# A change to a kernel

A Trainium2 kernel in raw Bass. Each change is traced through the code before it is run; then its result is given, and at the end why.

## The inputs

From the reference program:

~~~python
D_MODEL = 1024
BATCH = 1
SEQ = 512
DEPTH = 1
N_HEADS = 8
HEAD_DIM = 64
ATTN_WIDTH = N_HEADS * HEAD_DIM
KV_LATENT = 128
IDX_HEADS = 4
IDX_DIM = 32
TOPK_MAX = 256
Q_BLOCK = 128
ATTN_SCALE = HEAD_DIM ** -0.5
IDX_W_SCALE = (IDX_HEADS ** -0.5) * (IDX_DIM ** -0.5)
POOL_WINDOWS = (2, 4, 8, 16)
POOL_GROUPS = 4
POOL_GROUP_DIM = 128
POOL_WIDTH = POOL_GROUPS * POOL_GROUP_DIM
N_EXPERTS = 32
TOP_K = 4
D_FF = D_MODEL // 2
MOE_BLOCK = 512
SWIGLU_LIMIT = 7.0
SWIGLU_ALPHA = 1.702
RMS_EPS = 1e-6
COL_WIDTHS = (ATTN_WIDTH, KV_LATENT, IDX_HEADS * IDX_DIM, IDX_DIM, IDX_HEADS, POOL_WIDTH, D_MODEL, D_MODEL)
IN_WIDTH = sum(COL_WIDTHS)
SPLIT_OFFSETS = tuple(int(v) for v in np.cumsum(COL_WIDTHS)[:-1])
kernel_name = 'hybrid_dsa_pool_moe_adaln'
_drawn_inputs = setup_inputs
def setup_inputs(seed: int = 0) -> dict:
    key = jax.random.key(seed)
    ks = jax.random.split(key, 24)
    f32 = jnp.float32
    nrm = lambda k, shp, s: jax.random.normal(k, shp, f32) * s
    D = D_MODEL
    return {
        'x': nrm(ks[0], (BATCH, SEQ, D), 1.0),
        'c': nrm(ks[1], (BATCH, D), 1.0),
        'norm1_g': 1.0 + nrm(ks[2], (DEPTH, D), 0.05),
        'norm2_g': 1.0 + nrm(ks[3], (DEPTH, D), 0.05),
        'w_ada': nrm(ks[4], (DEPTH, D, 6 * D), 0.5 * D ** -0.5),
        'b_ada': nrm(ks[5], (DEPTH, 6 * D), 0.02),
        'w_in': nrm(ks[6], (DEPTH, D, IN_WIDTH), D ** -0.5),
        'kv_norm_g': 1.0 + nrm(ks[7], (DEPTH, KV_LATENT), 0.05),
        'w_uk': nrm(ks[8], (DEPTH, KV_LATENT, N_HEADS, HEAD_DIM), HEAD_DIM ** -0.5),
        'w_uv': nrm(ks[9], (DEPTH, KV_LATENT, N_HEADS, HEAD_DIM), KV_LATENT ** -0.5),
        'w_pool': nrm(ks[10], (DEPTH, POOL_GROUPS, POOL_GROUP_DIM, POOL_GROUP_DIM), POOL_GROUP_DIM ** -0.5),
        'pool_scale': 1.0 + nrm(ks[11], (DEPTH, POOL_WIDTH), 0.1),
        'w_a_up': nrm(ks[12], (DEPTH, ATTN_WIDTH, D), ATTN_WIDTH ** -0.5),
        'w_b_up': nrm(ks[13], (DEPTH, POOL_WIDTH, D), POOL_WIDTH ** -0.5),
        'w_out': nrm(ks[14], (DEPTH, D, D), D ** -0.5),
        'w_router': nrm(ks[15], (DEPTH, D, N_EXPERTS), D ** -0.5),
        'b_router': nrm(ks[16], (DEPTH, N_EXPERTS), 0.01),
        'w_gu': nrm(ks[17], (DEPTH, N_EXPERTS, D, 2 * D_FF), D ** -0.5),
        'b_gu': nrm(ks[18], (DEPTH, N_EXPERTS, 2 * D_FF), 0.02),
        'w_down': nrm(ks[19], (DEPTH, N_EXPERTS, D_FF, D), D_FF ** -0.5),
        'b_down': nrm(ks[20], (DEPTH, N_EXPERTS, D), 0.02),
        'final_g': 1.0 + nrm(ks[21], (D,), 0.05),
    }
def setup_inputs(seed=0):
    import zlib
    import numpy as np
    out = dict(_drawn_inputs(seed))
    spreads = {}
    factors = {'norm1_g': 2.991,
     'kv_norm_g': 4.879,
     'b_router': 11.006,
     'b_gu': 8.0,
     'b_down': 23.288,
     'norm2_g': 2.769}
    for name, (base, spread) in spreads.items():
        noise = np.random.default_rng([zlib.crc32(name.encode()), seed]).standard_normal(out[name].shape)
        drawn = base * np.exp(spread * noise) if base else spread * noise
        out[name] = __import__('jax').numpy.asarray(drawn.astype(out[name].dtype))
    for name, factor in factors.items():
        out[name] = (out[name] * factor).astype(out[name].dtype)
    return out
~~~

## The kernel

This version passes the check below. Parts that the changes do not touch are left out, as marked.

~~~python
import math
from contextlib import ExitStack
import concourse.bass as bass
from concourse import mybir
from concourse.alu_op_type import AluOpType as ALU
F32 = mybir.dt.float32
BF16 = mybir.dt.bfloat16
F32R = mybir.dt.float32r
U32 = mybir.dt.uint32
ACT = mybir.ActivationFunctionType
AX = mybir.AxisListType
P = 128
T, D = 512, 1024
C = T // P
KD = D // P
H, HD = 8, 64
# ... lines 17 to 23 left out
NE, TOPK, DFF = 32, 4, 512
KF = DFF // P
# ... lines 26 to 31 left out
COL_POOL = COL_TOK + TOKW
COL_GA = COL_POOL + PW
COL_GB = COL_GA + D
MASKED = -1e38
TAKEN = -3e38
HIDDEN = -1e30
NOWHERE = 4096.0
SLOTS = 96
NQ = 4
QW = D // NQ
# ... lines 42 to 49 stand in the diff
          slots=SLOTS):
    ctx = ExitStack()
    with ctx:
        def sb(name, shape, dt=F32):
            return ctx.enter_context(nc.sbuf_tensor(name, shape, dt))
        def sem(name):
            return ctx.enter_context(nc.semaphore(name))
        h2_dram = nc.dram_tensor("h2_rows", (T, D), F32).ap()
        y_dram = nc.dram_tensor("moe_rows", (T, D), F32).ap()
        ada_dram = nc.dram_tensor("ada_rows", (4, D), F32).ap()
# ... lines 60 to 62 left out
        small = sb("small", [P, 2048])
        apad = sb("apad", [P, PG, PAD + T])
        latent = sb("latent", [P, 2048])
        T3 = latent[:, 0:3 * T].rearrange("p (a t) -> p a t", a=3)
        ckv = latent[:, 3 * T:2048].rearrange("p (c l) -> p c l", c=C)
        wi = sb("wi", [P, C, IH])
        uvp = sb("uvp", [P, H, P])
        maskb = sb("maskb", [P, 1280])
# ... lines 71 to 101 left out
        sel3 = sb("sel3", [3 * NE, NE], BF16)
        WC = sb("WC", [P, NE])
        chosen = sb("chosen", [3 * NE, 2], BF16)
# ... lines 105 to 108 left out
        ps = ctx.enter_context(nc.psum_tensor("ps", [P, 8, CH], F32))
# ... lines 110 to 116 left out
        X = sb("X", [P, C, D])
# ... lines 118 to 128 left out
        h2 = [X[:, ch, :] for ch in range(C - 1)] + [apad_flat[:, PG * (PAD + T) - D:PG * (PAD + T)]]
# ... lines 130 to 142 left out
        ada_half = [small[0:97:32, 0:512], small[0:97:32, 1536:2048]]
# ... lines 144 to 147 left out
        uk = small[:, 0:512]
        ukT = area_b[:, 512:1024].rearrange("p (i t) -> p i t", i=4)
        wpool = small[:, 1536:2048].rearrange("p (g d) -> p g d", g=PG)
        relu = small[:, 512:1536].rearrange("p (i s) -> p i s", i=2)
        score = small[:, 0:512]
        bias_of = [maskb[:, 64 * ch * (ch + 1):64 * ch * (ch + 1) + P * (ch + 1)] for ch in range(C)]
# ... lines 154 to 166 left out
              for at in (2048, 4096)]
        b3 = maskb[0:3 * NE, 0:512].bitcast(BF16)
        braw = latent[0:3 * NE, 0:2 * T]
        bres = uvp[0:3 * NE, :, :].rearrange("p a t -> p (a t)")
        XG = apad_flat[:, 0:2 * SG * QW].rearrange("p (b g n) -> p b g n", b=2, g=SG)
        staged = [latent[:, 0:2 * T], n2b]
        xgT = [t.rearrange("p (k s) -> p k s", k=KD) for t in (mix[:, 0:KD * slots], natural[:, 0:KD * slots])]
        Y = mix[:, 1024:3072].rearrange("p (b d) -> p b d", b=2)
        up1, th, av = (t.rearrange("p (c q) -> p c q", c=3) for t in
# ... lines 176 to 182 stand in the diff
        combine = late[:, 0, :]
        place31 = late[0:slots, 1, 0:C]
        bdn = Y[P - NE:P, 1, :]
        fgb = late[:, 2:4, :].rearrange("p a t -> p (a t)")
        def ada_piece(j):
            return w_ada[0, :, j * CH:(j + 1) * CH].rearrange("(p k) n -> p k n", k=KD)
        def in_piece(at, width):
            return w_in[0, :, at:at + width].rearrange("(k p) n -> p k n", p=P)
        PIECES = ([("a", 0, ada_piece(0)), ("a", 2, ada_piece(2)), ("tok", 0, in_piece(COL_TOK, TOKW))]
                  + [("a", 1, ada_piece(1)), ("a", 3, ada_piece(3)), ("q", 0, in_piece(COL_Q, AW))]
                  + [("a", 4, ada_piece(4)), ("a", 5, ada_piece(5)), ("pool", 0, in_piece(COL_POOL, PW))]
                  + [("a", 6, ada_piece(6)), ("gb", 0, in_piece(COL_GB, CH)), ("a", 7, ada_piece(7))]
                  + [("a", 8, ada_piece(8)), ("a", 9, ada_piece(9)), ("gb", 1, in_piece(COL_GB + CH, CH))]
                  + [("a", 10, ada_piece(10)), ("a", 11, ada_piece(11))]
                  + [("wb", 0, w_b_up[0].rearrange("(k p) n -> p k n", p=P))]
                  + [("ga", i, in_piece(COL_GA + i * CH, CH)) for i in range(2)]
                  + [("wa", 0, w_a_up[0].rearrange("(k p) n -> p k n", p=P))]
                  + [("wo", i, w_out[0, :, i * CH:(i + 1) * CH].rearrange("(k p) n -> p k n", p=P))
                     for i in range(2)])
        slot_of = [0, 2, 0, 1, 3, 1] + [2, 0, 1] + [2, 0, 2] + [1, 2, 1] + [2, 2] + [0] + [2, 1] + [0] + [2, 1]
        before = [max((m for m in range(n) if slot_of[m] == slot_of[n]), default=None) for n in range(len(PIECES))]
# ... lines 204 to 214 left out
        JOBS = ([("sv", 0, "D")]
                + [("ada", 0, "A")] + [("xT", i, "A") for i in range(8)]
                + [("ada", 2, "A"), ("ada", 1, "A"), ("ada", 3, "A"), ("adac", 0, "D")]
                + [("tok", i, "D") for i in range(C)] + [("uk", 0, "A")] + [("tr", 0, "A"), ("tr", 1, "A")]
# ... lines 219 to 225 left out
        JOBS += [("L", i, "D") for i in range(4)] + [("gb", 0, "A"), ("ada", 7, "A")]
        for g in range(NGR):
# ... lines 228 to 230 left out
            if g < NGR - 1:
                JOBS += [("L", 4 * g + 4 + i, "D") for i in range(4)]
# ... lines 233 to 239 left out
            if g == 1:
                JOBS += [("row", 0, "D")]
            if g < 3:
                JOBS += [("ada", 8 + g, "A")]
        JOBS += [("B", m, "D") for m in range(KD)]
        JOBS += [("row", 1, "D")]
        JOBS += [("ga", 0, "A")]
        for m in range(KD):
            if m < KD - 1:
                JOBS += [("ga", m + 1, "A")]
            JOBS += [("A", m, "D")]
        JOBS += [("out", 2 * ch, "D") for ch in range(C)]
        JOBS += [("out", 2 * ch + 1, "D") for ch in range(C)]
        JOBS += [("h2T", i, "A") for i in range(6)]
        JOBS += [("rout", 0, "A"), ("rout", 1, "A"), ("rout", 2, "A"), ("h2T", 6, "A"), ("h2T", 7, "A"), ("rout", 3, "A"), ("rt", 0, "D"), ("rank", 0, "D"),
                 ("ix", 0, "D"), ("ix", 1, "D")]
        number = {(k, i): n for n, (k, i, _) in enumerate(JOBS)}
        emptied = [sum(1 for j in JOBS[:n + 1] if j[2] == JOBS[n][2]) for n in range(len(JOBS))]
        def bank(kind, i=0):
            return ps[:, (number[kind, i] - len(JOBS)) % 8, :]
# ... lines 260 to 269 left out
        job_done = sem("job_done")
        by_act, by_vec = sem("by_act"), sem("by_vec")
# ... lines 272 to 275 left out
        h2_out, y_begun = [sem("h2_out0"), sem("h2_out1")], [sem(f"y_begun{i}") for i in range(C)]
# ... lines 277 to 284 left out
        select_ok = sem("select_ok")
        max_ok, exp_ok, prob_ok = sem("max_ok"), sem("exp_ok"), sem("prob_ok")
        ss3_ok, h2_ok = sem("ss3_ok"), sem("h2_ok")
        nm_ok, ex_ok, wt_ok = sem("nm_ok"), sem("ex_ok"), sem("wt_ok")
        tok_ok, facts_ok, val_ok, rep_ok = sem("tok_ok"), sem("facts_ok"), sem("val_ok"), sem("rep_ok")
        staged_ok = sem("staged_ok")
        pool_steps, dve_steps = sem("pool_steps"), sem("dve_steps")
        up_ok, prod_ok = sem("up_ok"), sem("prod_ok")
        mask_ok, oh_ok, oh_used, idx_ok = sem("mask_ok"), sem("oh_ok"), sem("oh_used"), sem("idx_ok")
# ... lines 294 to 301 stand in the diff
        first_x_ok, xg_ok = sem("first_x_ok"), sem("xg_ok")
        actT_ok, y_ok = sem("actT_ok"), sem("y_ok")
        y_added = sem("y_added")
        narrow_done, y_left_ok, ov_nd = sem("narrow_done"), sem("y_left_ok"), sem("ov_nd")
        res_of = [sem(f"res{i}_of") for i in range(1, C)]
        bent_ok, res0_ok = sem("bent_ok"), sem("res0_ok")
        ov_go, ov_w, ov_oh, ov_ix, ov_idx, ov_xg = (sem("ov_" + n) for n in
                                                    ("go", "w", "oh", "ix", "idx", "xg"))
        ov_ch, ov_xt, ov_gu, ov_gt, ov_th, ov_av = (sem("ov_" + n) for n in
                                                    ("ch", "xt", "gu", "gt", "th", "av"))
        ov_at, ov_dn, ov_y, ov_add = (sem("ov_" + n) for n in ("at", "dn", "y", "add"))
        ov_rk, ov_i1, ov_up, ov_val, ov_rep = (sem("ov_" + n) for n in ("rk", "i1", "up", "val", "rep"))
        OVER = (T - 1) // slots
        moe_done, bd_ok, bd_in, fg_in = sem("moe_done"), sem("bd_ok"), sem("bd_in"), sem("fg_in")
        wtT_done, wtT_ok, yb_done = sem("wtT_done"), sem("wtT_ok"), sem("yb_done")
        place_ok, onehot_ok = sem("place_ok"), sem("onehot_ok")
        x2_ok, ss4_ok, res_ok, out_done = sem("x2_ok"), sem("ss4_ok"), sem("res_ok"), sem("out_done")
        def rows(dram):
            return dram.rearrange("(c p) d -> p c d", p=P)
        def spread(row, n=D):
# ... lines 322 to 349 stand in the diff
        BLOCKS = [(kind, m) for kind, count in (("q", 4), ("pool", PG), ("gb", KD), ("ga", KD)) for m in range(count)]
        block_no = {kb: n for n, kb in enumerate(BLOCKS)}
        turns = [(j[0], j[1]) for j in JOBS if (j[0], j[1]) in block_no or j[0] in ("B", "A")]
        turns += [("merged", k) for k in range(KD)]
        turn_no = {kb: n for n, kb in enumerate(turns)}
        wb_flat = wb_hl[:, :, :, :, :].rearrange("p b a k n -> p b a (k n)")
        def merged_part(k, a):
            return wb_flat[:, buffer_of(("merged", k)), a, 0:T]
        def w_out_part(k, a):
            return wb_flat[:, buffer_of(("merged", k)), a, T:T + CH]
        def buffer_of(kb):
            return turn_no[kb] % 2
        def buffer_free(eng, kb):
            if turn_no[kb] >= 2:
# ... lines 364 to 366 left out
                else:
                    eng.wait_ge(job_done, number[kind, m] + 1)
# ... lines 369 to 377 left out
        def _(sp):
            sp.dma_start(cnd[:, 0, :], c[0, :].rearrange("(p k) -> p k", k=KD)).then_inc(c_in, 16)
            sp.dma_start(X[:, :, :], rows(x[0])).then_inc(x_in, 16)
            sp.dma_start(sv[0:16, :], b_ada[0, 0:2 * D].rearrange("(r n) -> r n", n=P)).then_inc(sv_in, 16)
            sp.dma_start(sv[16:24, :], norm1_g[0].rearrange("(r n) -> r n", n=P)).then_inc(sv_in, 16)
            sp.dma_start(sv[24:28, :], pool_scale[0].rearrange("(r n) -> r n", n=P)).then_inc(sv_in, 16)
            def used(n):
                kind, i, _ = PIECES[n]
                if kind == "a":
                    sp.wait_ge(job_done, number["ada", i] + 1)
# ... lines 388 to 391 left out
                else:
                    sp.wait_ge(job_done, number[LAST_JOB[kind, i]] + 1)
            for n, (kind, i, src) in enumerate(PIECES):
                if before[n] is not None:
                    used(before[n])
                sp.dma_start(piece(kind, i), src).then_inc(piece_in[slot_of[n]], 16)
                if n == 4:
                    sp.dma_start(kvgb[:, :], spread(kv_norm_g[0], LAT)).then_inc(kvg_in, 16)
                if n == 5:
                    sp.dma_start(wr[:, :, :], w_router[0].rearrange("(p k) n -> p k n", k=KD)).then_inc(wr_in, 16)
                    sp.wait_ge(consts, 1)
                    sp.dma_start(br[0:NE, :], b_router[0].rearrange("(e o) -> e o", o=1)).then_inc(wr_in, 16)
# ... lines 404 to 468 stand in the diff
            for ch in range(C):
                if ch:
                    sp.wait_ge(res_of[ch - 1], 1)
                else:
                    sp.wait_ge(res_ok, 1)
                sp.dma_start(rows(out[0])[:, ch, :], res[:, ch, :]).then_inc(out_done, 16)
            sp.wait_ge(out_done, 16 * C)
        @block.gpsimd
        def _(pool):
# ... lines 478 to 512 left out
            link(nc.gpsimd.memset(sel3[:, :], 0.0))
            for part in range(3):
                link(nc.gpsimd.affine_select(out=sel3[:, :], in_=sel3[:, :], compare_op=ALU.not_equal, fill=1.0,
# ... lines 516 to 541 left out
            for g, w in enumerate(WINDOWS):
                block_low(block_no["pool", g] + 2)
                pool.wait_ge(by_act, emptied[number["pool", g]])
                if g == 0:
                    pool.wait_ge(job_done, number["qlat", H - 1] + 1)
# ... lines 547 to 558 left out
            pool.wait_ge(job_done, number["z", PG - 1] + 1)
            for half in range(2):
                pool.dma_start(ada_half[half],
                               b_ada[0, 2 * D:6 * D].rearrange("(r a n) -> r a n", r=4, a=2)[:, half, :]
# ... lines 563 to 565 left out
            pool.wait_ge(job_done, number["V", C - 1] + 1)
# ... lines 567 to 581 left out
            pool.wait_ge(by_vec, emptied[number["row", 1]])
# ... lines 583 to 590 left out
            pool.wait_ge(job_done, number["A", KD - 1] + 1)
            nc.gpsimd.memset(XG[:, :, :, :], 0.0).then_inc(xg_clear, 1)
            pool.wait_ge(xg_clear, 1)
            def begin_y(ch):
                pool.wait_ge(by_vec, emptied[number["out", 2 * ch + 1]])
                pool.dma_start(rows(y_dram)[:, ch, :], X[:, ch, :]).then_inc(y_begun[ch], 16)
            begin_y(0)
            for ch in range(C):
# ... lines 599 to 601 left out
                if ch >= 2:
                    pool.wait_ge(h2_out[ch % 2], 16)
                nc.gpsimd.tensor_copy(staged[ch % 2].rearrange("p (a k f) -> p k a f", a=NQ, k=KD),
                                      h2[ch].rearrange("p (k a f) -> p k a f", a=NQ, k=KD)).then_inc(staged_ok, 1)
                pool.wait_ge(staged_ok, ch + 1)
                pool.dma_start(rows(h2_dram)[:, ch, :], staged[ch % 2]).then_inc(h2_out[ch % 2], 16)
# ... lines 608 to 612 left out
            def gather(b, which, done):
                for g in range(SG):
                    pool.indirect_dma_start(out=XG[:, b, g, :], out_offset=None, in_=h2_quarters,
                                            in_offset=bass.IndirectOffsetOnAxis(ap=which(g), axis=0),
                                            bounds_check=last_quarter, oob_is_err=False).then_inc(done, 16)
            def scatter(b, which, done):
                pool.indirect_dma_start(out=y_dram, in_=Y[0:slots, b, :], in_offset=None,
                                        out_offset=bass.IndirectOffsetOnAxis(ap=which, axis=0),
                                        bounds_check=last_row, oob_is_err=False,
                                        compute_op=ALU.add).then_inc(done, 16)
# ... lines 623 to 633 left out
            for s_ in h2_out:
# ... lines 635 to 663 left out
            nc.gpsimd.tensor_tensor(attn[:, 0:D], Yin[:, 0, :], fgb, ALU.mult).then_inc(bent_ok, 1)
            pool.wait_ge(bent_ok, 1)
            pool.wait_ge(res0_ok, 1)
            nc.gpsimd.tensor_scalar(res[:, 0, :], attn[:, 0:D], rstd4[:, 0:1], None, ALU.mult).then_inc(res_ok, 1)
        @block.scalar
        def _(act):
# ... lines 670 to 674 left out
            def job(kind, i=0):
                act.wait_ge(job_done, number[kind, i] + 1)
# ... lines 677 to 681 left out
            for ch in range(C):
                link(nc.scalar.activation(xn[:, ch, :], X[:, ch, :], ACT.Square, accum_out=ss[:, ch:ch + 1]))
            nc.scalar.activation(ss, ss, ACT.Sqrt, scale=1.0 / D, bias=eps).then_inc(ss_ok, 1)
            act.wait_ge(rstd_ok, 1)
            for ch in range(C):
                nc.scalar.activation(xn[:, ch, :], X[:, ch, :], ACT.Copy,
# ... lines 688 to 712 left out
            act.wait_ge(job_done, number["ada", 3] + 1)
# ... lines 714 to 770 left out
            for g in range(NGR):
# ... lines 772 to 777 left out
                if g == NGR - 1:
                    act.wait_ge(job_done, number["L", 4 * NGR - 1] + 1)
# ... lines 780 to 806 left out
            act.wait_ge(job_done, number["B", KD - 1] + 1)
# ... lines 808 to 810 left out
            for m in range(KD):
                src = job("ga", m)
                if m >= 2:
                    act.wait_ge(by_vec, emptied[number["A", m - 2]])
# ... lines 815 to 817 left out
            for k in range(KD):
                front_came(act, "wo", 0)
                act.wait_ge(by_vec, emptied[number["A", k]])
# ... lines 821 to 832 left out
            for ch in range(C):
                act.wait_ge(by_vec, emptied[number["out", 2 * ch + 1]])
                link(nc.scalar.activation(sq, X[:, ch, :], ACT.Square, accum_out=ss3[:, ch:ch + 1]))
                nc.scalar.activation(ss3[:, ch:ch + 1], ss3[:, ch:ch + 1], ACT.Sqrt, scale=1.0 / D,
                                     bias=eps).then_inc(ss3_ok, 1)
            for ch in range(C - 1):
                h2T_copy(ch)
            for ch in range(C - 1):
                logits(ch)
            h2T_copy(C - 1)
            logits(C - 1)
            act.wait_ge(nm_ok, 1)
# ... lines 845 to 851 stand in the diff
            for e in range(NE - 1):
                if e:
                    act.wait_ge(av_ok, e)
                gate_sigmoid(e)
            act.wait_ge(wtT_done, 1)
            nc.scalar.activation(combine[P - NE:P, :], ps[P - NE:P, 7, :], ACT.Copy).then_inc(wtT_ok, 1)
            act.wait_ge(av_ok, NE - 1)
            gate_sigmoid(NE - 1)
            most = act.value_load(cmaxi[0:1, 0:1], min_val=0, max_val=T)
            with act.If(most > slots):
                with act.Fori(0, OVER) as r:
                    with act.Fori(0, NE) as e:
                        n = r * NE + e
                        act.wait_ge(ov_ix, n + 1)
                        nc.scalar.activation(chosen[:, 0:1], sel3[:, bass.ds(e, 1)], ACT.Copy).then_inc(ov_ch, 1)
                        act.wait_ge(ov_gu, n + 1)
# ... lines 868 to 870 left out
            for ch in range(C):
                act.wait_ge(x2_ok, ch + 1)
                link(nc.scalar.activation(res[:, ch, :], Yin[:, ch, :], ACT.Square, accum_out=ss4[:, ch:ch + 1]))
                nc.scalar.activation(ss4[:, ch:ch + 1], ss4[:, ch:ch + 1], ACT.Sqrt, scale=1.0 / D,
                                     bias=eps).then_inc(ss4_ok, 1)
        @block.vector
        def _(dve):
# ... lines 878 to 882 left out
            def job(kind, i=0):
                dve.wait_ge(job_done, number[kind, i] + 1)
# ... lines 885 to 894 left out
            v.tensor_copy(svT[:, :], job("sv")[:, 0:28]).then_inc(by_vec, 1)
            def modulation(half, done):
# ... lines 897 to 900 left out
                v.scalar_tensor_tensor(out=A1[:, at], in0=A1[:, at], scalar=1.0, in1=svT[:, 16 + 4 * half:20 + 4 * half],
                                       op0=ALU.add, op1=ALU.mult).then_inc(done, 1)
# ... lines 903 to 911 left out
            dve.wait_ge(by_vec, emptied[number["sv", 0]])
# ... lines 913 to 915 left out
            dve.wait_ge(by_act, emptied[number["xT", 7]])
# ... lines 917 to 919 left out
            modulation(1, by_vec)
            dve.wait_ge(by_vec, emptied[number["adac", 0]])
# ... lines 922 to 924 left out
            for ch in range(C):
                b_ = job("tok", ch)
                dve.wait_ge(ss2_ok, ch + 1)
                if ch >= 2:
                    dve.wait_ge(job_done, number["tr", ch - 2] + 1)
# ... lines 930 to 935 left out
                v.tensor_scalar(wi[:, ch, :], b_[:, 2 * P + IDIM:2 * P + IDIM + IH], IDX_SCALE, None,
                                ALU.mult).then_inc(by_vec, 1)
            dve.wait_ge(by_vec, emptied[number["tok", C - 1]])
            relus = [0]
            def select(ch, apart=False):
                n = P * (ch + 1)
                s = score[:, 0:n]
                for h in range(IH):
                    dve.wait_ge(by_act, emptied[number["idx", 4 * ch + h]])
# ... lines 945 to 971 left out
            def ada_rows(n):
                b_ = job("row", n)
                for j in range(4 * n + 4, 4 * n + 8):
                    r, half = (j - 4) // 2, (j - 4) % 2
                    row = small[32 * r:32 * r + 1, 1536 * half:1536 * half + CH]
                    last = v.tensor_tensor(row, b_[32 * (j % 4):32 * (j % 4) + 1, :], row, ALU.add)
                last.then_inc(by_vec, 1)
            last_scores = relu[:, 1, :]
            TAKES = (3, 3, 3, 3)
            def maxima(g):
                ch = g // 2
                n = P * (ch + 1)
                for i in range(4):
                    s = 4 * g + i
                    if g:
                        dve.wait_ge(job_done, number["PT", s - 4] + 1)
                    v.tensor_tensor_reduce(out=Lt[:, i, 0:n], in0=job("L", s)[:, 0:n], in1=bias_of[ch], scale=1.0,
                                           scalar=-3.0e38, op0=ALU.add, op1=ALU.max,
                                           accum_out=am[:, 0, s:s + 1]).then_inc(by_vec, 1)
                    dve.wait_ge(by_vec, emptied[number["L", s]])
# ... lines 992 to 1030 left out
            for m in range(KD):
                b_ = job("B", m)
                dve.wait_ge(by_act, emptied[number["gb", m]])
                v.scalar_tensor_tensor(out=mT[:, m, :], in0=mT[:, m, :], scalar=1.0, in1=b_, op0=ALU.add,
                                       op1=ALU.mult).then_inc(by_vec, 1)
# ... lines 1036 to 1047 left out
            for m in range(KD):
# ... lines 1049 to 1055 left out
                dve.wait_ge(by_act, emptied[number["ga", m]])
                t = relu[:, m % 2, :]
                link(v.scalar_tensor_tensor(out=t, in0=t, scalar=1.0, in1=b_, op0=ALU.add, op1=ALU.mult))
                v.tensor_tensor(mT[:, m, :], mT[:, m, :], t, ALU.add).then_inc(by_vec, 1)
# ... lines 1060 to 1067 left out
            def h2_rows(ch):
                dve.wait_ge(ss3_ok, ch + 1)
                link(v.reciprocal(rstd3[:, ch:ch + 1], ss3[:, ch:ch + 1]))
                link(v.scalar_tensor_tensor(out=natural, in0=X[:, ch, :], scalar=rstd3[:, ch:ch + 1], in1=A2b,
# ... lines 1072 to 1078 left out
            def x1_half(ch, half):
                b_ = job("out", 2 * ch + half)
                sl = slice(half * CH, (half + 1) * CH)
# ... lines 1082 to 1084 left out
                v.tensor_tensor(X[:, ch, sl], X[:, ch, sl], t, ALU.add).then_inc(by_vec, 1)
# ... lines 1086 to 1093 left out
            dve.wait_ge(by_vec, emptied[number["out", 2 * C - 1]])
            h2_rows(C - 1)
            v.tensor_copy(lg[:, :, 0:NE], job("rt")[:, 0:C * NE].rearrange("p (c e) -> p c e", c=C)).then_inc(by_vec, 1)
            dve.wait_ge(by_vec, emptied[number["rt", 0]])
# ... lines 1098 to 1108 left out
            def token_softmax():
                dve.wait_ge(ex_ok, C)
                link(v.tensor_tensor(wts[:, :, :], ex[:, :, :], mask[:, :, :], ALU.mult))
                link(v.reduce_sum(sm[:, 0, :], wts[:, :, :], axis=AX.X))
# ... lines 1113 to 1123 left out
            v.tensor_reduce(cmax[:, :], b_[:, C * NE:(C + 1) * NE], op=ALU.max, axis=AX.X)
# ... lines 1125 to 1127 left out
            v.tensor_scalar(rankm[:, :, :], rankm[:, :, :], -1.0, None, ALU.add).then_inc(by_vec, 1)
            dve.wait_ge(by_vec, emptied[number["rank", 0]])
            def activate(up_done, th_done, gate, prod, done, n):
                dve.wait_ge(*up_done)
                dve.wait_ge(*th_done)
                v.tensor_scalar(up1, ups, LIMIT + 1.0, 1.0 - LIMIT, ALU.min, ALU.max).then_inc(gate, 1)
                dve.wait_ge(gate, n)
                v.scalar_tensor_tensor(out=up1, in0=th, scalar=SIG_MAX, in1=up1, op0=ALU.min,
                                       op1=ALU.mult).then_inc(prod, 1)
                dve.wait_ge(prod, n)
                v.scalar_tensor_tensor(out=av, in0=gates, scalar=LIMIT, in1=up1, op0=ALU.min,
                                       op1=ALU.mult).then_inc(done, 1)
            def token_rows(b_, lo, n):
# ... lines 1141 to 1146 left out
                return v.reduce_sum(WC[0:slots, lo:lo + n], b_[0:slots, :, 3:6], axis=AX.X)
# ... lines 1148 to 1163 left out
            dve.wait_ge(h2_out[1], 8 * C)
# ... lines 1165 to 1169 left out
            def weigh_narrow(b, w, at=3):
                for j in range(4):
                    sl = slice(j * 2 * P, (j + 1) * 2 * P)
                    v.scalar_tensor_tensor(out=Y[SA:slots, b, sl], in0=ps[SB * j:SB * (j + 1), at + 1, 0:2 * P],
                                           scalar=WC[SA:slots, w:w + 1], in1=g2b[SA:slots, sl],
                                           op0=ALU.mult, op1=ALU.mult)
            def weigh_wide(b, w, done, at=3):
                for g in range(2):
                    sl = slice(g * CH, (g + 1) * CH)
                    v.scalar_tensor_tensor(out=Y[0:SA, b, sl], in0=ps[SA * g:SA * (g + 1), at, :], scalar=WC[0:SA, w:w + 1],
                                           in1=g2b[0:SA, sl], op0=ALU.mult, op1=ALU.mult).then_inc(done[g], 1)
            def weighted(e, b, reused=True, at=3):
                dve.wait_ge(narrow_done, e + 1)
# ... lines 1183 to 1208 stand in the diff
                    one_hot(g)
                if e + 1 < NE:
                    rows(e + 1)
                if e == 2:
                    dve.wait_ge(oh_used, NE // OHE)
                    token_rows(bank("ix", 1)[:, 6 * OHE:], 2 * OHE, NE - 2 * OHE).then_inc(val_ok, 1)
                if e == 3:
                    dve.wait_ge(rep_ok, 2)
                    quarter_rows(2 * OHE, NE - 2 * OHE)
                gated(e)
# ... lines 1219 to 1230 left out
            dve.wait_ge(job_done, number["rout", C - 1] + 1)
# ... lines 1232 to 1245 left out
            with dve.If(most > slots):
                with dve.Fori(0, OVER) as r:
# ... lines 1248 to 1250 left out
                    with dve.Fori(0, NE) as e:
                        n = r * NE + e
                        dve.wait_ge(ov_go, n + 1)
                        for ch in range(C):
                            last = v.tensor_scalar(oh[0][:, 0, ch, :], ranks[:, :], rankm[:, ch, bass.ds(e, 1)], None,
                                                   ALU.is_equal)
                        last = v.tensor_copy(ovf, facts[:, :, bass.ds(e, 1), :].rearrange("p c e a -> p c (e a)"))
# ... lines 1258 to 1261 left out
                        v.reduce_sum(WC[0:slots, 0:1], b_[0:slots, 3:6], axis=AX.X)
# ... lines 1263 to 1274 left out
                        activate((ov_gu, n + 1), (ov_th, n + 1), ov_up, ov_gt, ov_av, n + 1)
# ... lines 1276 to 1278 left out
                        dve.wait_ge(ov_dn, n + 1)
# ... lines 1280 to 1300 left out
        def _(pe):
            mm = nc.tensor.matmul
            def start(kind, i=0):
                n = number[kind, i]
                if n >= 8:
                    pe.wait_ge(by_act if JOBS[n - 8][2] == "A" else by_vec, emptied[n - 8])
# ... lines 1307 to 1313 left out
            def chain(out_, pairs, done=None, by=1, start_=True):
                for n, (a, b) in enumerate(pairs):
                    last = mm(out_, a, b, start=(n == 0 and start_), stop=(n == len(pairs) - 1))
                if done is not None:
                    last.then_inc(done, by)
                return last
            def emptied_by(kind, i=0):
                n = number[kind, i]
                pe.wait_ge(by_act if JOBS[n][2] == "A" else by_vec, emptied[n])
# ... lines 1323 to 1325 left out
            def ada_part(j):
# ... lines 1327 to 1329 left out
                for k in range(KD):
                    at = 32 * (k % 4)
                    last = mm(b_[at:at + 32, :], cnd[:, 2, k:k + 1].broadcast_to([P, 32]), w[:, k, :], start=(k < 4),
                              stop=(k >= 4), tile_position=(0, at))
# ... lines 1334 to 1386 left out
            def index_chunk(ch):
# ... lines 1388 to 1390 left out
                for h in range(IH):
                    b_ = start("idx", 4 * ch + h)
                    r = slice(IDIM * h, IDIM * (h + 1))
                    mm(b_[:, 0:P * (ch + 1)], qiT[r, ch * P:(ch + 1) * P], kiT[r, 0:P * (ch + 1)], start=True,
                       stop=True, tile_position=(IDIM * h, 0)).then_inc(job_done, 1)
# ... lines 1396 to 1411 left out
            for h in range(H):
# ... lines 1413 to 1415 left out
                mm(b_, ukT[r, h // 2, :], qT[r, h // 2, :], start=True, stop=True,
                   tile_position=(HD * (h % 2), 0)).then_inc(job_done, 1)
# ... lines 1418 to 1422 left out
            def ada_sums(n):
                b_ = start("row", n)
                for j in range(4 * n + 4, 4 * n + 8):
                    emptied_by("ada", j)
                    at = 32 * (j % 4)
                    last = mm(b_[at:at + 32, :], ones[:, 0:32], acc[j], start=True, stop=True, tile_position=(0, at))
# ... lines 1429 to 1442 left out
            for g in range(NGR):
# ... lines 1444 to 1465 left out
                if hh:
# ... lines 1467 to 1469 left out
                    for a in range(4):
                        for q in range(2):
                            at = HD * q
                            last = mm(b_[at:at + HD, a * P:(a + 1) * P], uvp[:, 2 * a + q, at:at + HD],
                                      o_latT[:, 2 * a + q, :], start=True, stop=True, tile_position=(0, at))
# ... lines 1475 to 1505 left out
            def router(ch):
# ... lines 1507 to 1510 left out
                for k in range(KD):
                    at = NE * (k % 4)
                    last = mm(b_[at:at + NE, 0:P], wr[:, k, :], h2T[:, k, ch * P:(ch + 1) * P], start=(k < 4),
                              stop=(k >= 4), tile_position=(0, at))
# ... lines 1515 to 1538 left out
            b_ = start("rt")
# ... lines 1540 to 1549 left out
                chain(b_[:, ch * NE:(ch + 1) * NE], [(onesb[:, :], maskh[:, k, :]) for k in range(ch)]
                      + [(tri[:, :], maskh[:, ch, :])])
            chain(b_[:, C * NE:(C + 1) * NE], [(onesb[:, :], maskh[:, k, :]) for k in range(C)], job_done)
            def up_all(b, bias, arrived, done, between={}):
                for g in range(SG):
                    for j in range(4):
                        mm(ps[SB * j:SB * (j + 1), g, 0:2 * P], bias.broadcast_to([3 * NE, SB]), b3_of[:, j, :, :],
                           start=True, stop=False, tile_position=(0, SB * j))
                for k in range(KD):
                    w = arrived(k)
# ... lines 1560 to 1567 stand in the diff
                return last
            def down_narrow(act, arrived, at=3):
                for k in range(KF):
# ... lines 1571 to 1577 stand in the diff
                for k in range(KF):
# ... lines 1579 to 1608 stand in the diff
                              start=True, stop=True, tile_position=(0, SB * a))
                return last
            def quarter_rows(lo, n):
                pe.wait_ge(val_ok, 1 if lo == 0 else 2)
                for g in range(SG):
                    last = quarter_copies(g, g * n, n, val[0:slots, lo:lo + n])
                last.then_inc(rep_ok, 1)
            def places(g):
                pe.wait_ge(oh_ok, g + 1)
                if g == 0:
# ... lines 1619 to 1638 left out
            def expert(e, groups=()):
                if e:
                    pe.wait_ge(xg_ok, e)
                    pe.wait_ge(av_ok, e)
# ... lines 1643 to 1660 left out
            for ch in range(C):
                last = mm(ps[P - NE:P, 7, ch * P:(ch + 1) * P], wts[:, ch, :], ident[:, :], start=True, stop=True,
                          tile_position=(0, P - NE))
# ... lines 1664 to 1670 left out
            with pe.If(most > slots):
                with pe.Fori(0, OVER) as r:
                    with pe.Fori(0, NE) as e:
                        n = r * NE + e
                        pe.wait_ge(ov_oh, n + 1)
                        for ch in range(C):
                            last = mm(ps[0:slots, 7, 0:6], oh[0][:, 0, ch, :], ovf[:, ch, :], start=(ch == 0), stop=(ch == C - 1))
                        last.then_inc(ov_ix, 1)
                        pe.wait_ge(ov_val, n + 1)
                        for g in range(SG):
                            last = quarter_copies(g, g, 1, val[0:slots, 0:1])
# ... lines 1682 to 1692 stand in the diff
            pe.wait_ge(onehot_ok, 1)
            pe.wait_ge(y_left_ok, NE)
            for ch in range(C):
                for half in range(2):
                    if half:
                        pe.wait_ge(y_ok, NE)
                    last = mm(ps[:, 2 * ch + half, :], combine[:, ch * P:(ch + 1) * P], Y[:, 1, half * CH:(half + 1) * CH],
                              start=True, stop=True)
                last.then_inc(yb_done, 1)
_INS = ['x', 'c', 'norm1_g', 'norm2_g', 'w_ada', 'b_ada', 'w_in', 'kv_norm_g', 'w_uk', 'w_uv', 'w_pool',
        'pool_scale', 'w_a_up', 'w_b_up', 'w_out', 'w_router', 'b_router', 'w_gu', 'b_gu', 'w_down', 'b_down',
        'final_g']
def kernel(**inputs):
# ... lines 1706 to 1715 left out
    args.append(nc.dram_tensor("out_0_dram", (1, T, D), F32, kind="ExternalOutput").ap())
# ... lines 1717 to 1719 left out
~~~

## The check

Each version is built for the chip and then run in the instruction-level simulator with its race detector on. The run must end, and the outputs must be finite and agree with the reference within bounds. A version can fail by a data race, a semaphore race, a deadlock, NaN or inf, wrong values, a read of memory that it has not written, or a refusal by the build. The simulator fills memory that was never written with NaN and refuses most reads of bytes that still belong to an earlier tile.

## Change 1, to the kernel above

~~~diff
--- before.py
+++ after.py
@@ -42,8 +42,8 @@
 SG = SLOTS // 32
 CH = 512
 SA, SB = 64, SLOTS - 64
-PER = 6
-PRE = 18
+PER = 3
+PRE = 8
 SIG_MAX = 1.0 / (1.0 + math.exp(-ALPHA * LIMIT))
 def trunk(nc, x, c, norm1_g, norm2_g, w_ada, b_ada, w_in, kv_norm_g, w_uk, w_uv, w_pool, pool_scale,
           w_a_up, w_b_up, w_out, w_router, b_router, w_gu, b_gu, w_down, b_down, final_g, out,
@@ -176,7 +176,7 @@
                        (mix[:, 3584:3584 + 3 * P], attn[:, 512:512 + 3 * P], attn[:, 1024:1024 + 3 * P]))
         actT = [attn[:, at:at + KF * slots].rearrange("p (k s) -> p k s", k=KF) for at in (0, 1536)]
         gates, ups = ps[:, 0:SG, 0:P], ps[:, 0:SG, P:2 * P]
-        b3_of = maskb[0:3 * NE, 0:512].bitcast(BF16).rearrange("p (n j f) -> p j n f", j=4, f=32)
+        b3_of = maskb[0:3 * NE, 0:512].bitcast(BF16).rearrange("p (n j f) -> p j n f", j=4, f=P)
         facts = maskb[:, 512:512 + C * NE * 3].bitcast(BF16).rearrange("p (c e a) -> p c e a", c=C, a=6)
         ovf = maskb[:, 1024:1024 + C * 3].bitcast(BF16).rearrange("p (c a) -> p c a", c=C)
         late = small[:, :].rearrange("p (a t) -> p a t", a=4)
@@ -294,8 +294,8 @@
         b3_ok = sem("b3_ok")
         act_chain, dve_chain, pool_chain = sem("act_chain"), sem("dve_chain"), sem("pool_chain")
         xg_in = [sem("xg_in0"), sem("xg_in1")]
-        half_in = [sem(f"half_in{i}") for i in range(PRE)]
-        half_used = sem("half_used")
+        block_in = [sem(f"block_in{i}") for i in range(PRE)]
+        blocks_used = sem("blocks_used")
         tx_done = sem("tx_done")
         first_ok = sem("first_ok")
         th_ok, av_ok = sem("th_ok"), sem("av_ok")
@@ -322,28 +322,21 @@
             return row.rearrange("(o n) -> o n", o=1).broadcast_to([P, n])
         def up_source(e, q):
             gu = w_gu[0, bass.ds(e, 1), :, :].rearrange("a (p k) n -> p (a k n)", k=KD)
-            return gu[:, q * PAIR:(q + 1) * PAIR]
-        def down_source(e, q):
-            dn = w_down[0, bass.ds(e, 1), :, :].rearrange("a (k p) n -> p (a k) n", k=KF)
-            return dn[:, 2 * q:2 * q + 2, :]
-        PAIR = 2 * D
+            return gu[:, q * BLOCK:(q + 1) * BLOCK]
+        def down_source(e):
+            return w_down[0, bass.ds(e, 1), :, :].rearrange("a (p k) n -> p (a k n)", k=KF)
+        BLOCK = 4 * D
         pairs = [area_b[:, :], area_a[:, :], ring[slot_of[NFP - 3]], hT[:, :, :].rearrange("p k t -> p (k t)"), ring3[:, :],
                  ring[slot_of[NFP - 2]], ring[slot_of[NFP - 1]]]
-        last_pair = X[:, :, :].rearrange("p c d -> p (c d)")
-        homes = ([t[:, i * PAIR:(i + 1) * PAIR] for t in pairs for i in range(2)] + [small[:, :], latent[:, :]]
-                 + [last_pair[:, i * PAIR:(i + 1) * PAIR] for i in range(2)])
-        kept = [i for i in range(PRE) if i != 2 * len(pairs)]
-        home_of = list(range(PRE)) + [kept[i % len(kept)] for i in range(NE * PER - PRE)]
+        homes = pairs + [X[:, :, :].rearrange("p c d -> p (c d)")]
         Yin = pairs[0].rearrange("p (c d) -> p c d", c=C)
         res = pairs[2].rearrange("p (c d) -> p c d", c=C)
-        def half_home(n):
-            return homes[home_of[n]]
-        def held_before(n):
-            return max(m for m in range(n) if home_of[m] == home_of[n])
+        def home(n):
+            return homes[n % PRE]
         def up_no(e, q):
-            return q if isinstance(e, int) and e == 0 else e * PER - 2 + q
-        def down_no(e, q):
-            return e * PER + (4 if isinstance(e, int) and e == NE - 1 else 8) + q
+            return q if e == 0 else e * PER - 1 + q
+        def down_no(e):
+            return e * PER + (2 if e == NE - 1 else 4)
         def front_came(eng, kind, i=0):
             n = place[kind, i]
             eng.wait_ge(piece_in[slot_of[n]], 16 * (slot_of[:n + 1].count(slot_of[n])))
@@ -404,65 +397,47 @@
             sp.wait_ge(job_done, number["ga", KD - 1] + 1)
             for ch in range(C):
                 sp.dma_start(X[:, ch, :], rows(x[0])[:, ch, :]).then_inc(rows_back[ch], 16)
-            def load_up(e, q, n):
-                sp.dma_start(half_home(n), up_source(e, q)).then_inc(half_in[home_of[n]], 16)
-            def load_down(e, q, n):
-                sp.dma_start(half_home(n).rearrange("p (k n) -> p k n", k=2), down_source(e, q)).then_inc(half_in[home_of[n]], 16)
-            load_up(0, 0, 0)
-            load_up(0, 1, 1)
-            load_up(0, 2, 2)
-            load_up(0, 3, 3)
+            def load_up(e, q):
+                n = up_no(e, q)
+                sp.dma_start(home(n), up_source(e, q)).then_inc(block_in[n % PRE], 16)
+            def load_down(e):
+                n = down_no(e)
+                sp.dma_start(home(n), down_source(e)).then_inc(block_in[n % PRE], 16)
+            load_up(0, 0)
+            load_up(0, 1)
             used(NFP - 3)
-            load_up(1, 0, 4)
-            load_up(1, 1, 5)
+            load_up(1, 0)
             sp.wait_ge(job_done, number["A", KD - 1] + 1)
-            load_up(1, 2, 6)
-            load_up(1, 3, 7)
+            load_up(1, 1)
             used(NFP - 2)
-            load_down(0, 0, 8)
-            load_down(0, 1, 9)
-            load_up(2, 0, 10)
-            load_up(2, 1, 11)
+            load_down(0)
+            load_up(2, 0)
             used(NFP - 1)
-            load_up(2, 2, 12)
-            load_up(2, 3, 13)
-            sp.wait_ge(by_vec, emptied[number["out", 2 * C - 1]])
-            load_down(1, 0, 14)
-            sp.wait_ge(job_done, number["rt", 0] + 1)
-            sp.wait_ge(h2_out[0], 8 * C)
-            load_down(1, 1, 15)
+            load_up(2, 1)
             sp.wait_ge(tx_done, 1)
             for s_ in y_begun:
                 sp.wait_ge(s_, 16)
-            load_up(3, 0, 16)
-            load_up(3, 1, 17)
-            def refill_up(e, q):
-                n = up_no(e, q)
-                sp.wait_ge(half_used, held_before(n) + 1)
-                load_up(e, q, n)
-            def refill_down(e, q):
-                n = down_no(e, q)
-                sp.wait_ge(half_used, held_before(n) + 1)
-                load_down(e, q, n)
+            sp.wait_ge(staged_ok, C - 1)
+            load_down(1)
             for e in range(3, NE):
-                for q in range(2 if e == 3 else 0, 4):
-                    refill_up(e, q)
                 for q in range(2):
-                    refill_down(e - 1, q)
+                    sp.wait_ge(blocks_used, up_no(e, q) - PRE + 1)
+                    load_up(e, q)
+                sp.wait_ge(blocks_used, down_no(e - 1) - PRE + 1)
+                load_down(e - 1)
                 if e == 5:
                     sp.dma_start(bdn, b_down[0]).then_inc(bd_in, 16)
                     sp.dma_start(fgb, spread(final_g)).then_inc(fg_in, 16)
-            for q in range(2):
-                refill_down(NE - 1, q)
+            sp.wait_ge(blocks_used, down_no(NE - 1) - PRE + 1)
+            load_down(NE - 1)
             most = sp.value_load(cmaxi[0:1, 0:1], min_val=0, max_val=T)
             with sp.If(most > slots):
                 with sp.Fori(0, OVER) as r:
                     with sp.Fori(0, NE) as e:
                         sp.wait_ge(ov_go, r * NE + e + 1)
-                        for q in range(4):
-                            sp.dma_start(half_home(q), up_source(e, q)).then_inc(ov_w, 16)
                         for q in range(2):
-                            sp.dma_start(half_home(4 + q).rearrange("p (k n) -> p k n", k=2), down_source(e, q)).then_inc(ov_w, 16)
+                            sp.dma_start(home(q), up_source(e, q)).then_inc(ov_w, 16)
+                        sp.dma_start(home(2), down_source(e)).then_inc(ov_w, 16)
             sp.wait_ge(moe_done, 1)
             for ch in range(C):
                 sp.dma_start(Yin[:, ch, :], rows(y_dram)[:, ch, :]).then_inc(rows_back[ch], 16)
@@ -845,7 +820,7 @@
             for ch in range(C):
                 nc.scalar.activation(ex[:, ch, :], lg[:, ch, 0:NE], ACT.Exp, bias=nm1[:, ch:ch + 1]).then_inc(ex_ok, 1)
             def gate_sigmoid(e):
-                act.wait_ge(half_used, up_no(e, 3) + 1)
+                act.wait_ge(blocks_used, up_no(e, 1) + 1)
                 nc.scalar.activation(th, gates, ACT.Sigmoid, scale=ALPHA).then_inc(th_ok, 1)
             act.wait_ge(tx_done, 1)
             nc.scalar.activation(xgT[0], turned(4), ACT.Copy).then_inc(first_x_ok, 1)
@@ -1183,26 +1158,26 @@
                 if reused:
                     dve.wait_ge(y_added, e * 16 - 16)
                 weigh_narrow(b, e, at)
-                dve.wait_ge(half_used, down_no(e, 1) + 1)
+                dve.wait_ge(blocks_used, down_no(e) + 1)
                 weigh_wide(b, e, (y_left_ok, y_ok), at)
             def turn_act(b, done):
                 v.transpose(actT[b].rearrange("p k (g s) -> p g k s", g=SG),
-                            av.rearrange("p g (k f) -> p g k f", k=KF)).then_inc(done, 1)
+                            av.rearrange("p g (f k) -> p g k f", k=KF)).then_inc(done, 1)
             def turn_rows(b, done):
                 v.transpose(xgT[b].rearrange("p k (g s) -> p g k s", g=SG),
                             XG[:, b, :, :].rearrange("p g (k f) -> p g k f", k=KD)).then_inc(done, 1)
             def gated(e):
-                activate((half_used, up_no(e, 3) + 1), (th_ok, e + 1), up_ok, prod_ok, av_ok, e + 1)
+                activate((blocks_used, up_no(e, 1) + 1), (th_ok, e + 1), up_ok, prod_ok, av_ok, e + 1)
                 dve.wait_ge(av_ok, e + 1)
                 if e > 1:
-                    dve.wait_ge(half_used, down_no(e - 2, 1) + 1)
+                    dve.wait_ge(blocks_used, down_no(e - 2) + 1)
                 turn_act(e % 2, actT_ok)
             def rows(e):
                 dve.wait_ge(xg_in[e % 2], (e + 1) // 2 * 16 * SG)
                 if e == 1:
                     dve.wait_ge(tx_done, 1)
                 else:
-                    dve.wait_ge(half_used, up_no(e - 2, 3) + 1)
+                    dve.wait_ge(blocks_used, up_no(e - 2, 1) + 1)
                 turn_rows(e % 2, xg_ok)
             def expert(e, b, reused=True, groups=()):
                 for g in groups:
@@ -1560,8 +1535,8 @@
                     for g in range(SG):
                         for j in range(4):
                             last = mm(ps[SB * j:SB * (j + 1), g, 0:2 * P], xgT[b][:, k, SB * g:SB * (g + 1)],
-                                      w[:, k % 2, j, :, :], start=False, stop=(k == KD - 1), tile_position=(0, SB * j))
-                    if done is not None and k % 2:
+                                      w[:, k % 4, j, :, :], start=False, stop=(k == KD - 1), tile_position=(0, SB * j))
+                    if done is not None and k % 4 == 3:
                         last.then_inc(done, 1)
                     if k in between:
                         between[k]()
@@ -1571,7 +1546,7 @@
                     w = arrived(k)
                     for j in range(4):
                         last = mm(ps[SB * j:SB * (j + 1), at + 1, 0:2 * P], act[:, k, SA:slots],
-                                  w[:, k % 2, 2 * P * j:2 * P * (j + 1)], start=(k == 0), stop=(k == KF - 1),
+                                  w[:, k, 2 * P * j:2 * P * (j + 1)], start=(k == 0), stop=(k == KF - 1),
                                   tile_position=(0, SB * j))
                 return last
             def down_wide(act, home, done, at=3):
@@ -1579,30 +1554,30 @@
                     w = home(k)
                     for g in range(2):
                         last = mm(ps[SA * g:SA * (g + 1), at, :], act[:, k, 0:SA],
-                                  w[:, k % 2, g * CH:(g + 1) * CH], start=(k == 0), stop=(k == KF - 1),
+                                  w[:, k, g * CH:(g + 1) * CH], start=(k == 0), stop=(k == KF - 1),
                                   tile_position=(0, SA * g))
-                    if done is not None and k % 2:
+                    if done is not None and k == KF - 1:
                         last.then_inc(done, 1)
                 return last
             def up_view(n):
-                return half_home(n).rearrange("p (k n j f) -> p k j n f", k=2, j=4, f=32)
+                return home(n).rearrange("p (k n j f) -> p k j n f", k=4, n=2, j=4, f=P)
             def down_view(n):
-                return half_home(n).rearrange("p (k n) -> p k n", k=2)
+                return home(n).rearrange("p (k n) -> p k n", k=KF)
             def came(n):
-                pe.wait_ge(half_in[home_of[n]], 16 * home_of[:n + 1].count(home_of[n]))
+                pe.wait_ge(block_in[n % PRE], n // PRE * 16 + 16)
             def up(e, between={}):
                 def arrived(k):
-                    if k % 2 == 0:
-                        came(up_no(e, k // 2))
-                    return up_view(up_no(e, k // 2))
-                up_all(e % 2, sel3[:, e:e + 1], arrived, half_used, between)
+                    if k % 4 == 0:
+                        came(up_no(e, k // 4))
+                    return up_view(up_no(e, k // 4))
+                up_all(e % 2, sel3[:, e:e + 1], arrived, blocks_used, between)
             def down(e, at=3):
                 def arrived(k):
-                    if k % 2 == 0:
-                        came(down_no(e, k // 2))
-                    return down_view(down_no(e, k // 2))
+                    if k == 0:
+                        came(down_no(e))
+                    return down_view(down_no(e))
                 down_narrow(actT[e % 2], arrived, at).then_inc(narrow_done, 1)
-                down_wide(actT[e % 2], lambda k: down_view(down_no(e, k // 2)), half_used, at)
+                down_wide(actT[e % 2], lambda k: down_view(down_no(e)), blocks_used, at)
             def quarter_copies(g, at, n, values):
                 for a in range(NQ):
                     last = mm(ps[SB * a:SB * (a + 1), 5, at:at + n], ident[0:slots, SB * g:SB * (g + 1)], values,
@@ -1682,11 +1657,11 @@
                         last.then_inc(ov_rep, 1)
                         pe.wait_ge(ov_ch, n + 1)
                         pe.wait_ge(ov_xt, n + 1)
-                        pe.wait_ge(ov_w, n * 96 + 96)
-                        up_all(0, chosen[:, 0:1], lambda k: up_view(k // 2), None).then_inc(ov_gu, 1)
+                        pe.wait_ge(ov_w, n * 48 + 48)
+                        up_all(0, chosen[:, 0:1], lambda k: up_view(k // 4), None).then_inc(ov_gu, 1)
                         pe.wait_ge(ov_at, n + 1)
-                        down_narrow(actT[0], lambda k: down_view(4 + k // 2))
-                        down_wide(actT[0], lambda k: down_view(4 + k // 2), None).then_inc(ov_dn, 1)
+                        down_narrow(actT[0], lambda k: down_view(2))
+                        down_wide(actT[0], lambda k: down_view(2), None).then_inc(ov_dn, 1)
                 pe.wait_ge(ov_y, OVER * NE)
             pe.wait_ge(wtT_ok, 1)
             pe.wait_ge(bd_ok, 1)
~~~

### Trace

1. The hunks, in order.
- `PER` 6→3 and `PRE` 18→8.
- `b3_of` is split with f=128.
- `half_in`/`half_used` become `block_in`/`blocks_used`.
- Sources, `homes` and the numbering change; `small` and `latent` stop being homes.
- The SP load sequence and its waits change, as do the overflow loads.
- Wait counts change in `gate_sigmoid`, `weighted`, `gated` and `rows`.
- `turn_act` reads `av` as (f k).
- PE views, increments and `came` change.
- The overflow `ov_w` count goes 96→48.

2. Numbering. `up_no(0,q)` = 0,1. `up_no(1,·)` = 2,3, `down_no(0)` = 4, `up_no(2,·)` = 5,6, `down_no(1)` = 7, `up_no(3,·)` = 8,9, `down_no(2)` = 10. Middle: `up_no(16,·)` = 47,48 and `down_no(15)` = 49. Last: `up_no(31,·)` = 92,93, `down_no(30)` = 94, and `down_no(31)` = 93+2 = 95. That makes 96 blocks, each once, in the order in which the waits imply PE uses them (up 0, up 1, down 0, up 2, ...).

3. Do the increments agree? `up_all` increments when `k % 4 == 3`, at k=3 and k=7: two per expert. `down_wide` increments only at `k == KF - 1`, after g=1: one. After block n the count is n+1. `gate_sigmoid(0)` waits for 2, and `weighted(0)` for 5. For e=2, `rows` waits for `up_no(0,1)+1` = 2 and `gated` for `down_no(0)+1` = 5. For e=31 they wait for `up_no(29,1)+1` = 88 and `down_no(29)+1` = 92. Each count in `rows` and `gated` marks the last reader of the buffer about to be overwritten. The narrow matmuls precede the wide ones, and the Trainium skill, TensorE page, states that matmuls complete in program order, so the single down increment covers both.

4. Arrival. `came(n)` waits on `block_in[n % 8]` for `n // 8 * 16 + 16`: n=0 gives 16, n=8 gives 32 on semaphore 0, n=95 gives 192 on semaphore 7 (blocks 7,15,...,95 are twelve loads). Could two DMAs be in flight on one semaphore? Block n+8 is issued only after `blocks_used >= n+1`, which PE raises after `came(n)`. They never overlap.

5. Refills. Block 8 waits for count 1, block 9 for 2, block 10 for 3; the last waits are 85, 86, 87 and then 88 for block 95. All equal n-7, the use of block n-8 in that home. No cycle: block 8 needs only block 0 used, and block 7 is the last initial load, needed first by down 1.

6. Initial homes. Block 0 → `area_b`, 1 → `area_a`, 2 → `ring[slot_of[NFP-3]]` after `used(NFP-3)`. Block 3 → `hT` after job A 7; 4 → `ring3` and 5 → `ring[slot_of[NFP-2]]` after `used(NFP-2)`; 6 → the last ring slot after `used(NFP-1)`. The old halves (0,1), (2,3), (4,5), (6,7), (8,9), (10,11), (12,13) went to the same memory behind the same waits. Each home is 4096 columns (`X` is C·D = 4096, `hT` 8·512).

7. `X`, now home 7. Removed before it: `by_vec` of out 7, `job_done` of rt, and `h2_out[0] >= 32`. Could the load overwrite X while something reads it? `y_begun` on all four chunks covers the DMA reads. `staged_ok >= 3` covers the Pool copies of chunks 0 to 2, since `h2[3]` lives in `apad_flat`. PE posts `tx_done`, and PE had to get through the h2T transposes and the rank job to reach it. Rank needs the router results of all chunks, hence `h2_rows(3)`, which waits for `ss3_ok` 4 and so follows ScalarE's last Square. The `tx_done` producer line is left out, but `act.wait_ge(tx_done, 1)` followed by the copy of `turned(4)` into `xgT[0]` places it after the router. The dropped waits guarded `small` and `latent`, which no weight load touches now.

8. `small` still receives `fgb` at e=5. By then SP has waited for `blocks_used >= down_no(4)-8+1` = 13. Those uses follow `av_ok` from Vector and `first_x_ok` from ScalarE, so the front-end users of `small` are behind it. `bdn` lies in `Y` and is placed as before. Closed.

9. Gate/up columns. `up_source` gives [P, 8192] in (k n), and `BLOCK` = 4096 is four rows k. `up_view` splits 4·2·4·128 = 4096. For k=5, `arrived` returns block `up_no(e,1)` and `w[:, 1, j]` is right. The moving operand is [P,2,128], 256 columns, matching `0:2 * P`. Position n·128+f in quadrant j is source column n·512 + j·128 + f. Gates take columns 0 to 511 and ups 512 to 1023, as the old n=8, f=32 split did. `b3_of` has 1024 bf16 = 2·4·128 and the same order, so each bias meets its column.

10. Does the hidden index survive to the down projection? In quadrant j, `av` position is 4f+k with f in 0..31, so hidden = 128j + 4f + k. After 32×32 transposes element f lands at partition p = 32j+f, chunk k: hidden = 4p + k. `down_source` is now `(p k)` with k=4, row 4p+k. Example: j=2, f=5, k=3 gives 279, and p=69 gives 4·69+3 = 279. They agree. Keeping the old (k p) on one side would have given wrong values; both sides moved.

11. The transpose operand. The input pattern is P, g=3, k=4 with step 1, f=32 with step 4: a partition dimension and three free ones, the same rank as the output pattern with its k step of 96. Both are fp32 in SBUF, 384 elements each. Nothing in the Trainium skill's Vector page forbids a stepped source for the 32×32 transpose.

12. Down views. `down_view` is [P,4,1024]; `w[:, k, 2P*j:...]` ends at 1024 for j=3 and `w[:, k, g*CH:...]` at 1024 for g=1. The parameter `home` in `down_wide` shadows the function only there, and the caller passes a lambda, so k resolves correctly.

13. Overflow. Three DMAs per expert add 48, and PE waits for n·48+48, a full total. `up_view(k // 4)` reads homes 0 and 1, `down_view(2)` home 2: the same areas as the old halves 0 to 5. The SP load still follows `ov_go`. The last regular tenants 88, 89 and 90 precede up 31.

14. Epilogue. `Yin` is home 0 and `res` home 2, both as before, filled after `moe_done`.

15. Weighing. No fault is found. The riskiest new access is block 7 into `X` with fewer waits, closed by `tx_done`, the four `y_begun` waits and `sp.wait_ge(staged_ok, C - 1)`. Next is the hidden permutation, closed by the `(p k)` form of `down_source`. The forecast is a pass.

Verdict before the run: it passes the check (chance of passing: 88 in 100).

### Result

The version passed the check. It also gave the right result on a Trainium2 chip.

## Why change 1 passed

A near version failed with a data race:

~~~text
RaceCondition: Single-core race (core 0)
WRITE(X) without proper synchronization with prior op READ(X) which is Pool instruction #119, but this WRITE is only synchronized with Pool instructions through #116. The current op is SDMA packets on HWDGE queue of SP (qSPDynamicHW) engines 0,1,2,3,4,5,6,7,8,9,10,11,12,13,14,15 (#42 on engine 0).
Prior Instruction I-584 :  PL TensorCopy wait:S[h2_out0]>=16 out=[dt.float32@latent_set:[[2048, 128], [32, 8], [256, 4], [1, 32]]] in=[dt.float32@X_set+2048:[[4096, 128], [1, 1024]]]  update:S[staged_ok]++1
[cut]
~~~

From that version to this one:

~~~diff
--- before.py
+++ after.py
@@ -418,4 +418,5 @@
             for s_ in y_begun:
                 sp.wait_ge(s_, 16)
+            sp.wait_ge(staged_ok, C - 1)
             load_down(1)
             for e in range(3, NE):
~~~

The change could most easily have broken at block 7. The line `homes = pairs + [X[:, :, :].rearrange("p c d -> p (c d)")]` makes all of `X` one weight home, and `load_down(1)` overwrites it while Pool may still be copying from it.

The old code waited for `h2_out[0]` at `8 * C` = 32. That value means the stores of chunks 0 and 2 from `staged[0]` had completed, so Pool's copies of those chunks had too. The wait stood before the `latent` load but also covered the later `X` loads. The change removes it.

`sp.wait_ge(staged_ok, C - 1)` replaces it. Pool's copies each add 1, so 3 means that chunks 0, 1 and 2 have been read. Chunk 3 comes from `apad_flat`, so 3 is enough.

The near version lacks only that line. Its message names Pool #119, a TensorCopy that reads `X_set+2048` (chunk 2), writes `latent_set`, waits for `h2_out0` >= 16 and updates `staged_ok`. SP's DMA write was ordered with Pool only through #116, so the `y_begun` and `tx_done` waits did not reach that copy. The rule comes from the code and the message: an overwriting DMA needs a wait that covers the completion of every other engine's reads.

The hidden index is also consistent: `"p g (f k) -> p g k f"` and `"a (p k) n -> p (a k n)"` both give 4p + k.

The trace in hindsight. The forecast was right. Step 7 decided it, citing `staged_ok >= 3` for chunks 0 to 2.

Step 7 is false in "The dropped waits guarded `small` and `latent`": the dropped `h2_out[0]` wait at 32 also ordered Pool's copy of chunk 2 out of `X`.

Step 8 is false in "`blocks_used >= down_no(4)-8+1` = 13": `down_no(4)` is 16, so the wait is for 9. Count 9 means block 8, the first of expert 3, has been used, which still follows `av_ok` 3.

Step 7's placing of `tx_done` rested on left-out PE lines. The pass settles for the simulator, and the chip's right result supports, the doubts about `X`, the stepped transpose source and the column order.

To carry over. When a change turns a buffer into a DMA target or drops a wait, list every engine that still reads that buffer and find the wait that covers each one's last read. A removed wait may have protected more than the buffer it stood beside.
